# A change to a kernel

A Trainium2 kernel in raw Bass. Each change is traced through the code before it is run; then its result is given, and at the end why.

## The inputs

From the reference program:

~~~python
D_MODEL = 1024
BATCH = 1
SEQ = 256
DEPTH = 2
GRID_W = 64
ROPE_THETA = 10000.0
Q_BLOCK = 128
EPS = 1e-6
GQA_HEADS = 8
GQA_KV_HEADS = 2
GQA_GROUP = GQA_HEADS // GQA_KV_HEADS
GQA_HEAD_DIM = D_MODEL // 16
GQA_Q_W = GQA_HEADS * GQA_HEAD_DIM
GQA_KV_W = GQA_KV_HEADS * GQA_HEAD_DIM
MLA_HEADS = 8
MLA_NOPE_DIM = D_MODEL // 16
MLA_ROPE_DIM = D_MODEL // 32
MLA_V_DIM = D_MODEL // 16
MLA_QK_DIM = MLA_NOPE_DIM + MLA_ROPE_DIM
MLA_Q_RANK = (3 * D_MODEL) // 8
MLA_KV_RANK = D_MODEL // 4
MLA_OUT_W = MLA_HEADS * MLA_V_DIM
D_FF = 4 * D_MODEL
SPLIT_SIZES = (GQA_Q_W, GQA_KV_W, GQA_KV_W, MLA_Q_RANK, MLA_KV_RANK, MLA_ROPE_DIM, 2 * D_MODEL)
IN_W = sum(SPLIT_SIZES)
SPLIT_POINTS = [int(v) for v in np.cumsum(SPLIT_SIZES)[:-1]]
CHUNK = 64
RET_HEADS = 4
RET_DK = 64
RET_DV = 64
RET_THETA = 10000.0
DIFF_HEADS = 4
DIFF_DK = 64
DIFF_DV = 2 * DIFF_DK
ROPE_THETA_2 = 500000.0
ROPE_DIMS = DIFF_DK // 4
GLA_HEADS = 4
GLA_DK = 32
GLA_DV = 64
GLA_RANK = 16
N_GROUPS = 8
def setup_inputs(seed=0):
    out = dict(first_inputs(seed))
    for name, value in second_inputs(seed + 1).items():
        if name != "x":
            out[name + "_2"] = value
    return out
def setup_inputs(seed=0):
    import zlib
    import numpy as np
    out = dict(_drawn_inputs(seed))
    spreads = {}
    factors = {'b_mod_2': 2.992,
     'norm1_g_2': 8.0,
     'norm2_g_2': 5.113,
     'ret_norm_g_2': 8.0,
     'diff_q_g_2': 8.0,
     'diff_k_g_2': 8.0,
     'lam_q1_2': 8.0,
     'lam_k1_2': 8.0,
     'lam_q2_2': 8.0,
     'lam_k2_2': 8.0,
     'diff_sub_g_2': 8.0,
     'gla_w_a2_2': 3.653,
     'gla_b_a_2': 8.0,
     'gla_norm_g_2': 8.0,
     'router_b_2': 3.259}
    for name, (base, spread) in spreads.items():
        noise = np.random.default_rng([zlib.crc32(name.encode()), seed]).standard_normal(out[name].shape)
        drawn = base * np.exp(spread * noise) if base else spread * noise
        out[name] = jnp.asarray(drawn.astype(out[name].dtype))
    for name, factor in factors.items():
        out[name] = (out[name] * factor).astype(out[name].dtype)
    return out
~~~

## The kernel

This version passes the check below. Parts that the changes do not touch are left out, as marked.

~~~python
import math
from contextlib import ExitStack
import numpy as np
import concourse.bass as bass
from concourse import mybir
F32 = mybir.dt.float32
I32 = mybir.dt.int32
U32 = mybir.dt.uint32
ALU = mybir.AluOpType
ACT = mybir.ActivationFunctionType
AX = mybir.AxisListType
DEPTH = 2
# ... lines 13 to 46 left out
class Queue:
    def __init__(self, sem, eng):
        self.sem, self.eng, self.n, self.seen = sem, eng, 0, {}
    def wait(self, *waits):
        for sem, v in flat(waits):
            if self.seen.get(id(sem), 0) < v:
                self.eng.wait_ge(sem, v)
                self.seen[id(sem)] = v
    def do(self, fn, *waits):
        if self.eng is not None:
            self.wait(*waits)
            fn(self.eng).then_inc(self.sem, 1)
        self.n += 1
        return (self.sem, self.n)
    def seq(self, fn, *waits):
        return self.do(fn, self.last(), *waits)
    def last(self):
        return (self.sem, self.n) if self.n else None
# ... lines 65 to 82 left out
def build(nc, d, out):
    with ExitStack() as ctx:
        def sb(name, n, dt=F32):
            return ctx.enter_context(nc.sbuf_tensor("t_" + name, [128, n], dt))
        def sem(name):
            return ctx.enter_context(nc.semaphore(name))
        ring = sb("ring", NSLOT * SLOT)
        X = sb("x", 2048)
# ... lines 91 to 94 left out
        growA = sb("growa", 1024)
        growB = sb("growb", 1024)
# ... lines 97 to 103 left out
        iota = sb("iota", 128)
        tri = sb("tri", 128)
        pow2 = sb("pow2", 32)
# ... lines 107 to 113 left out
        small = sb("small", 512)
        posi = sb("posi", 2, I32)
        idx8 = sb("idx8", 16, U32)
        flags = sb("flags", 34, I32)
        AR = sb("arena", ARENA)
        PS = ctx.enter_context(nc.psum_tensor("ps", [128, 8, 512], F32))
        sems = [sem(n) for n in ("s_vec", "s_act", "s_pe", "s_pool")]
        osems = [sem(n) for n in ("s_vec_more", "s_act_more", "s_pe_more")]
        s_const, s_const2 = sem("s_const"), sem("s_const2")
# ... lines 123 to 128 stand in the diff
            more = [VO, AO, TO]
            regs = [eng.alloc_register(f"{me}_flag{i}") for i in range(3)] if me in "VAT" else None
            def dma(dst, src, s, value, *waits):
                if S.eng is not None:
                    S.wait(*waits)
                    S.eng.dma_start(dst, src).then_inc(s, 16)
                return (s, value)
            def fv(t, off, *dims):
                n = int(np.prod(dims))
                ap = t[:, off:off + n]
                if len(dims) == 2:
                    ap = ap.rearrange("p (a b) -> p a b", a=dims[0])
                elif len(dims) == 3:
                    ap = ap.rearrange("p (a b c) -> p a b c", a=dims[0], b=dims[1])
                elif len(dims) == 4:
                    ap = ap.rearrange("p (a b c e) -> p a b c e", a=dims[0], b=dims[1], c=dims[2])
                return ap
# ... lines 146 to 156 stand in the diff
                for dst, src in ((ropeA, "k_ropea"), (ropeB, "k_ropeb"), (r1, "v_r1"), (ones, "k_ones"),
                                 (iota, "k_iota"), (tri, "k_tri"), (pow2, "k_pow2"), (rb, "v_rb"),
                                 (dmask, "k_dmask"), (gmask, "k_gmask"), (rmask, "k_rmask"), (trig, "k_freq"),
                                 (posi, "v_pos")):
                    n += 16
                    dma(dst[:, :], d[src], s_const2, n)
                n += 16
                return dma(fv(rw, 0, 8, 32), d["router_w_2"].rearrange("(k p) n -> p k n", p=128), s_const2, n)
# ... lines 165 to 168 left out
            def load(pieces):
# ... lines 170 to 172 left out
                for src, o, dims, stride in pieces:
# ... lines 174 to 177 left out
                    tok = dma(dst, src, s_slot[i], counts[i], s.free)
# ... lines 179 to 200 left out
            def mm(e, o, l, r, first, last, **kw):
                return e.matmul(o, l, r, start=first, stop=last, **kw)
            def group(bank, cols, pairs, *waits, parts=slice(0, 128)):
                def fn(e):
                    n = len(pairs)
                    for i, (l, r) in enumerate(pairs):
                        ins = mm(e, bank.ap[parts, cols[0]:cols[1]], l, r, i == 0, i == n - 1)
# ... lines 208 to 229 left out
            def rstd(ss, n, off, inv, *waits):
                o = small[:, off:off + n]
                t = V.seq(lambda e: e.tensor_scalar(o, ss, inv, EPS, ALU.mult, ALU.add), *waits)
                return G.seq(lambda e: e.tensor_tensor(o, o, half[:, 0:n], ALU.pow), t, CONST)
            def everyone():
                return [q.last() for q in (V, A, T, G)]
            banks, upper = Banks(list(range(8))), Banks([4, 5, 6, 7])
            def norm_to_T(gain, shift, xtiles, *waits, mid=None):
                x3, xn3 = fv(X, 0, 2, 1024), fv(XN, 0, 2, 1024)
                done, xtoks = [], {}
                for t in range(2):
# ... lines 241 to 250 stand in the diff
                                                       ALU.pow), v, CONST)
                    v = V.do(lambda e: e.tensor_scalar(xn3[:, t, :], x3[:, t, :], small[:, o + 3:o + 4], None,
                                                       ALU.mult), g, a, V.last())
                    if t and mid:
                        mid(done)
                    for j in range(2):
# ... lines 257 to 262 left out
                        if shift is None or j == 0:
                            tok = V.do(lambda e: e.tensor_tensor(
                                dst, b4, bc(gain[:, 4 * j:4 * j + 4].unsqueeze(2), [128, 4, 128]), ALU.mult),
                                p, waits)
                            b.free = [tok]
                            if shift is not None:
                                tok = V.seq(lambda e: e.tensor_tensor(
                                    dst, dst, bc(shift[:, 4 * j:4 * j + 4].unsqueeze(2), [128, 4, 128]), ALU.add))
# ... lines 271 to 281 left out
            def silu_factor(dst, src, n, *waits):
                a = A.seq(lambda e: e.activation(dst, src, ACT.Exp, scale=-1.0), *waits)
                V.seq(lambda e: e.tensor_scalar(dst, dst, 1.0, None, ALU.add), a)
                return V.seq(lambda e: e.reciprocal(dst, dst))
            cact = small[:, 400:408]
            c_col = cv[:, CV["c"]:CV["c"] + 8]
            silu_factor(small[:, 408:416], c_col, 8, CONST)
            V.seq(lambda e: e.tensor_tensor(cact, c_col, small[:, 408:416], ALU.mult))
# ... lines 290 to 310 left out
            def residual(bk, row, normed, ready, *waits):
                x3 = fv(X, 0, 2, 1024)
                def tile(t):
                    o = 16 + 8 * t
                    r = None
                    if normed:
                        for h in range(2):
                            a = A.do(lambda e: e.activation(fv(XN, 512 * (2 * t + h), 512), bk[2 * t + h].ap,
                                                            ACT.Square, scale=1.0 / 32,
                                                            accum_out=small[:, o + h:o + h + 1]), ready[t], waits)
                        v = V.seq(lambda e: e.tensor_scalar(small[:, o + 2:o + 3], small[:, o:o + 1],
                                                            small[:, o + 1:o + 2], EPS, ALU.add, ALU.add), a)
                        r = G.seq(lambda e: e.tensor_tensor(small[:, o + 3:o + 4], small[:, o + 2:o + 3],
                                                            half[:, 0:1], ALU.pow), v)
                    for h in range(2):
                        b = bk[2 * t + h]
                        tmp = fv(XN, 512 * (2 * t + h), 512)
                        if normed:
                            v = V.do(lambda e: e.scalar_tensor_tensor(
                                tmp, b.ap, small[:, o + 3:o + 4], row[:, h * 512:h * 512 + 512], ALU.mult, ALU.mult),
# ... lines 331 to 338 left out
            def first_part(dst, w, c0, n, ready, phase):
                s, wt, tok = load_cols(w, c0, n)
                b = upper.take()
                p = group(b, (0, n), [(ut[:, k, 0:128], wt[:, k, :]) for k in range(8)], tok, ready)
                x = evac(dst[:, 0, c0:c0 + n], b.ap[:, 0:n], p, phase, eng=A)
                b.free = [x]
                part[c0] = (s, wt, tok, x)
            def project(dst, w, cols, ready, phase=(), between={}):
                toks = []
                for c0, n in cols:
# ... lines 349 to 362 left out
            def read_flags(*waits):
                if regs:
                    q = [q for q in (V, A, T) if q.eng is not None][0]
                    q.wait(*waits)
                    for i in range(2):
                        eng.reg_load(regs[i], flags[0:1, i:i + 1])
            def when_more(e_, r, body):
                before = [q.last() for q in more]
# ... lines 371 to 378 left out
                if r == 1:
                    eng.reg_alu(regs[2], regs[e_ // 16], 1 << (e_ % 16), ALU.bitwise_and)
                    guard = eng.If_cmp(regs[2], 0, "IS_GT")
                else:
                    eng.reg_load(regs[2], flags[0:1, 2 + e_:3 + e_])
# ... lines 384 to 387 left out
                if own[0].n > n0[i]:
                    with eng.Else():
                        own[0].wait(before[i])
                        eng.sem_inc(own[0].sem, own[0].n - n0[i])
                own[0].seen, main[0].seen = seen
            def small_load(dst, src, *waits):
                i = misc[0] % 12
                misc[0] += 1
                return dma(dst, src, s_misc[i], 16 * ((misc[0] + 11) // 12), *waits)
            def rowb(t, off, n, shape):
                ap = t[:, off:off + n]
                for _ in range(len(shape) - 2):
                    ap = ap.unsqueeze(1)
                return bc(ap, shape)
            def angles(*waits):
                pf = small[:, 124:126]
# ... lines 404 to 408 left out
                V.seq(lambda e: e.tensor_tensor(ang, bc(pf.unsqueeze(2), [128, 2, 40]), fv(trig, 0, 2, 40), ALU.mult))
# ... lines 410 to 420 left out
                V.seq(lambda e: e.tensor_scalar(R4[:, 1, :, :], ang, math.pi / 2, None, ALU.add))
                rint(N4, R4, inv, MAGIC)
                for part in (TWO_PI_HI, TWO_PI_LO):
                    V.seq(lambda e, part=part: e.scalar_tensor_tensor(
# ... lines 425 to 431 stand in the diff
                ph = everyone()
                z = fv(AR, 0, 2, 1440)
                R = norm_to_T(cv[:, CV["pre_mix", l]:CV["pre_mix", l] + 8], None, xtiles, CONST, ph_ut,
                              mid=lambda r: first_part(z, d["w_in"][l], 0, 512, r, ph))
                ph = everyone()
# ... lines 437 to 446 left out
                Zt = project(z, d["w_in"][l], [(0, 512), (512, 512), (1024, 416)], R, ph)
                if l == 0:
                    CONST2 = load_constants()
                negb = small[:, 32:48]
                bg = CV["b_gate", l]
                vnb = V.seq(lambda e: e.tensor_scalar(negb, cv[:, bg:bg + 16], -1.0, None, ALU.mult), ph)
                gexp = []
                for c in range(4):
                    s, wt, tok = load_cols(d["w_in"][l], 1440 + 512 * c, 512)
                    for j in range(2):
# ... lines 457 to 461 left out
                        for jj in range(2):
                            m = 4 * c + 2 * j + jj
                            a = A.do(lambda e, b=b, jj=jj, m=m: e.activation(
                                gT[:, m, :], b.ap[:, 256 * jj:256 * jj + 256], ACT.Exp, scale=-1.0,
                                bias=negb[:, m:m + 1]), p, ph, vnb)
# ... lines 467 to 474 left out
                st = fv(small, 64, 2, 12)
                V.seq(lambda e: e.tensor_reduce(st[:, :, 0:10], t1.rearrange("p t (h d) -> p t h d", d=64), AX.X, ALU.add))
# ... lines 477 to 485 left out
                g = G.seq(lambda e: e.tensor_tensor(small[:, 64:88], small[:, 64:88], half[:, 0:24], ALU.pow), v)
                z4 = z[:, :, 0:640].rearrange("p t (h d) -> p t h d", d=64)
                V.seq(lambda e: e.tensor_tensor(z4, z4, bc(st[:, :, 0:10].unsqueeze(3), [128, 2, 10, 64]), ALU.mult), g)
# ... lines 489 to 493 left out
                V.seq(lambda e: e.tensor_tensor(t14, z4, bc(cosA.unsqueeze(2), [128, 2, 10, 64]), ALU.mult))
                for t in range(2):
# ... lines 496 to 498 left out
                    for f in range(2):
                        V.seq(lambda e, z5=z5, o5=o5, s5=s5, f=f: e.tensor_tensor(
                            o5[:, :, :, f, :], z5[:, :, :, 1 - f, :],
                            bc(s5[:, :, f, :].unsqueeze(1), [128, 10, 2, 16]), ALU.mult))
                vq = V.seq(lambda e: e.tensor_tensor(z[:, :, 0:640], t1, t2, ALU.add))
                for kv in range(2):
                    vk = V.seq(lambda e, kv=kv: e.tensor_copy(
                        kd[:, :, kv, :, :], bc(z[:, :, 512 + 64 * kv:576 + 64 * kv].unsqueeze(2), [128, 2, 2, 64])))
                def gate_share(m, n):
                    V.seq(lambda e: e.tensor_scalar(gT[:, m:m + n, :], gT[:, m:m + n, :], 1.0, None, ALU.add),
                          gexp[m // 4])
                    V.seq(lambda e: e.reciprocal(gT[:, m:m + n, :], gT[:, m:m + n, :]))
# ... lines 511 to 516 left out
                def rope_b(x4, tmp, nh, *waits, ts=(0, 1)):
# ... lines 518 to 520 left out
                    V.seq(lambda e: e.tensor_tensor(ta[:, sl], x4[:, sl], bc(cosB[:, sl, :].unsqueeze(2),
                                                                             [128, len(ts), nh, 32]), ALU.mult), *waits)
                    for t in ts:
                        for b2 in range(2):
                            for f in range(2):
                                o, i = 16 * b2 + 8 * f, 16 * b2 + 8 * (1 - f)
                                V.seq(lambda e, t=t, o=o, i=i: e.tensor_tensor(
                                    tb[:, t, :, o:o + 8], x4[:, t, :, i:i + 8],
                                    bc(sinB[:, t, o:o + 8].unsqueeze(1), [128, nh, 8]), ALU.mult))
                    return V.seq(lambda e: e.tensor_tensor(x4[:, sl], ta[:, sl], tb[:, sl], ALU.add))
                vkr = rope_b(z[:, :, 1408:1440].unsqueeze(2), SC, 1)
                V.seq(lambda e: e.tensor_copy(kc[:, 0, :, 64:96], bc(z[:, 0, 1408:1440].unsqueeze(1), [128, 8, 32])))
                vkc = V.seq(lambda e: e.tensor_copy(kc[:, 1, :, 64:96], bc(z[:, 1, 1408:1440].unsqueeze(1), [128, 8, 32])))
# ... lines 534 to 599 left out
                def attn_a(h, mla, turned_):
# ... lines 601 to 614 left out
                    P = P2.take()
                    for t in range(2):
                        a = A.do(lambda e, t=t: e.activation(P.ap[:, t, :], s3[:, t, :], ACT.Exp, scale=scale,
                                                             bias=small[:, o + 2 + t:o + 3 + t],
                                                             accum_out=small[:, o + 4 + t:o + 5 + t]), v, P.free, start)
# ... lines 620 to 675 left out
                gr = small_load(growA[:, :], bc(d["post_mix_g"][l:l + 1, :], [128, 1024]), ph)
# ... lines 677 to 686 left out
                xtiles = residual(bk, growA, True, ready, gr)
                if stop == ("mix", l):
                    break
                ph = everyone()
# ... lines 691 to 699 left out
                R = norm_to_T(cv[:, CV["pre_ffn", l]:CV["pre_ffn", l] + 8], None, xtiles, T.last(), mid=first_up)
                ph = everyone()
# ... lines 702 to 739 left out
                for c in range(8):
# ... lines 741 to 749 left out
                    if c == 4:
                        gr = small_load(growA[:, :], bc(d["post_ffn_g"][l:l + 1, :], [128, 1024]), start)
# ... lines 752 to 757 left out
                xtiles, ph_ut = residual(bk, growA, True, ready, gr), T.last()
# ... lines 759 to 761 left out
            for l in range(DEPTH):
                if stop and stop[0] in ("mix", "ffn"):
                    break
                ph = everyone()
                lam_init = 0.8 - 0.6 * math.exp(-0.3 * l)
                mc = 48 * l
                Ac = small[:, 128:144]
                V.seq(lambda e: e.scalar_tensor_tensor(Ac[:, 0:8], modc[:, mc + 8:mc + 16], 1.0,
                                                       cv[:, CV["norm1", l]:CV["norm1", l] + 8], ALU.add, ALU.mult), ph)
                v = V.seq(lambda e: e.scalar_tensor_tensor(Ac[:, 8:16], modc[:, mc + 32:mc + 40], 1.0,
                                                           cv[:, CV["norm2", l]:CV["norm2", l] + 8], ALU.add, ALU.mult))
                rr2 = small_load(r2[:, :], d["v_r2"][l], ph)
# ... lines 774 to 780 stand in the diff
                S1 = SA + 4608
                gq, gk = fv(AR, SA, 256), fv(AR, SA + 256, 256)
                E8, Q8 = fv(AR, SA + 512, 8, 256), fv(AR, SA + 2560, 8, 256)
                lam = small[:, 144:152]
                neglam = lam[:, 5:6]
                dd = z2[:, :, 1024:2048]
                d4 = dd.rearrange("p t (h d) -> p t h d", d=64)
                rr, rT = fv(XN, 0, 2, 512), fv(XN, 1024, 4, 256)
                got = {}
                def gate_diag(c0, tmp):
                    dg = fv(AR, tmp, 8, 128)
                    return V.seq(lambda e: e.tensor_tensor(dg, bc(ident[:, :].unsqueeze(1), [128, 8, 128]),
                                                        bc(modc[:, c0:c0 + 8].unsqueeze(2), [128, 8, 128]), ALU.mult),
                              ph)
                def gate_row(dst, tmp, v):
                    for n in range(2):
                        b = banks.take()
                        p = group(b, (0, 512), [(ones[:, 0:128], fv(AR, tmp + 512 * n, 512))], v)
                        b.free = [evac(dst[:, 512 * n:512 * n + 512], b.ap, p, ph, eng=A)]
                    return p
                def rotate(xa, xb, oa, ob, tmps, cos, sin, shape, *waits):
                    for o, x, c in ((tmps[0], xa, cos), (tmps[1], xb, sin), (tmps[2], xa, sin), (tmps[3], xb, cos)):
                        V.seq(lambda e, o=o, x=x, c=c: e.tensor_tensor(o, x, bc(c.unsqueeze(2), shape), ALU.mult), *waits)
                    V.seq(lambda e: e.tensor_tensor(oa, tmps[0], tmps[1], ALU.subtract))
                    return V.seq(lambda e: e.tensor_tensor(ob, tmps[2], tmps[3], ALU.add))
                def silu_gate(g, tmp, x):
                    silu_factor(tmp, g, 0, x, V.last())
                    return V.seq(lambda e: e.tensor_tensor(g, g, tmp, ALU.mult))
                def gla_prep(x):
# ... lines 810 to 812 left out
                    p = turn([(b.ap[:, w * 256 + t * 128:w * 256 + t * 128 + 128],
                               z2[:, t, 2560 + 128 * w:2688 + 128 * w], 128) for w in range(2) for t in range(2)],
                             b.free, x)
                    evac(gq, b.ap[:, 0:256], p, ph, eng=A, scale=32 ** -0.5)
                    b.free = [evac(gk, b.ap[:, 256:512], p, ph, eng=A)]
                    b = banks.take()
                    p = turn([(b.ap[0:16, t * 128:t * 128 + 128], z2[:, t, 3072:3088], 128) for t in range(2)], b.free)
                    x = evac(gaT, b.ap[0:16, 0:256], p, ph, eng=A)
# ... lines 821 to 824 left out
                    v = V.seq(lambda e: e.tensor_scalar(la, b.ap[:, 0:256], cv[:, gb:gb + 1], None, ALU.add), p, ph)
# ... lines 826 to 833 left out
                    for i, w in enumerate((64, 32, 16, 8, 4, 2, 1, 128)):
                        g3 = GG.rearrange("p (n w) -> p n w", w=2 * w)
                        o3 = E8[:, i, :].rearrange("p (n w) -> p n w", w=2 * w)
                        V.seq(lambda e, g3=g3, o3=o3, w=w: e.tensor_tensor(
                            o3, g3, bc(g3[:, :, w - 1:w], [128, 128 // w, 2 * w]), ALU.subtract))
# ... lines 839 to 841 left out
                    V.seq(lambda e: e.tensor_tensor(Q8, E8, bc(gq.unsqueeze(1), [128, 8, 256]), ALU.mult), a)
                    V.seq(lambda e: e.tensor_tensor(E8, E8, bc(gk.unsqueeze(1), [128, 8, 256]), ALU.mult))
                    got["gla"] = silu_gate(z2[:, :, 3088:3344], fv(AR, S1, 2, 256), x)
                def ret_rotate(x):
                    x5 = z2[:, :, 0:512].rearrange("p t (h f q) -> p t h f q", f=2, q=32)
                    o5 = rr.rearrange("p t (h f q) -> p t h f q", f=2, q=32)
# ... lines 848 to 857 stand in the diff
                        p = turn([(b.ap[:, i * 256 + t * 128:i * 256 + t * 128 + 128],
                                   rr[:, t, (2 * j + i) * 128:(2 * j + i) * 128 + 128], 128)
# ... lines 860 to 865 stand in the diff
                            xl, r2[:, R2[a_]:R2[a_] + 64], r2[:, R2[b_]:R2[b_] + 64], 1.0, 0.0, ALU.mult, ALU.add,
                            lam[:, i:i + 1]), rr2)
                    a = A.seq(lambda e: e.activation(lam[:, 2:4], lam[:, 0:2], ACT.Exp), v)
                    V.seq(lambda e: e.tensor_tensor(lam[:, 4:5], lam[:, 3:4], lam[:, 2:3], ALU.subtract), a)
                    V.seq(lambda e: e.tensor_scalar(neglam, lam[:, 4:5], -lam_init, None, ALU.add))
# ... lines 871 to 878 stand in the diff
                    v = V.seq(lambda e: e.tensor_reduce(ss.rearrange("p (t h) -> p t h", t=2),
                                                        sq.rearrange("p t (h d) -> p t h d", d=64), AX.X, ALU.add))
                    g = rstd(ss, 32, 280, 1.0 / 64, v)
                    r3 = small[:, 280:312].rearrange("p (t h) -> p t h", t=2)
                    V.seq(lambda e: e.tensor_tensor(d4, d4, bc(r3.unsqueeze(3), [128, 2, 16, 64]), ALU.mult), g)
                    for i, nm in enumerate(("dq", "dk")):
                        V.seq(lambda e, i=i, nm=nm: e.tensor_tensor(
                            d4[:, :, 8 * i:8 * i + 8, :], d4[:, :, 8 * i:8 * i + 8, :],
                            rowb(r2, R2[nm], 64, [128, 2, 8, 64]), ALU.mult))
# ... lines 888 to 897 stand in the diff
                    ss = small[:, 160:160 + 2 * H]
                    v = V.seq(lambda e: e.tensor_reduce(ss.rearrange("p (t h) -> p t h", t=2),
                                                        tmp.rearrange("p t (h d) -> p t h d", d=D), AX.X, ALU.add))
                    return rstd(ss, 2 * H, 200, 1.0 / D, v)
                def head_norm(off, H, D, gain, tmp, gate, x):
# ... lines 903 to 905 left out
                    r3 = small[:, 200:200 + 2 * H].rearrange("p (t h) -> p t h", t=2)
                    V.seq(lambda e: e.tensor_tensor(s4, s4, bc(r3.unsqueeze(3), [128, 2, H, D]), ALU.mult), g)
# ... lines 908 to 912 left out
                PA = Turn([fv(AR, S1 + 384 * i, 384) for i in range(3)])
                PB = Turn([fv(AR, S1 + 1152 + 384 * i, 384) for i in range(2)])
                aT2 = Turn([fv(AR, S1 + 1920 + 384 * i, 384) for i in range(2)])
                sc6 = Turn([fv(AR, S1 + 512 * i, 512) for i in range(6)])
                W4 = [fv(AR, MX + o, 384) for o in (256, 640, 1280, 1664)]
# ... lines 918 to 920 left out
                def ret_scores():
                    ws = []
                    for h in range(4):
# ... lines 924 to 930 left out
                        p = T.do(fn, b.free, got["rT"])
                        v = V.do(lambda e: e.tensor_tensor(W4[h], b.ap[:, 0:384], rmask[:, 384 * h:384 * h + 384],
                                                           ALU.mult), p, got["rowA"], got["rowB"])
# ... lines 934 to 936 left out
                def ret_out(ws):
                    for h, v in enumerate(ws):
                        w = W4[h]
                        vv = [z2[:, t, 512 + 64 * h:576 + 64 * h] for t in range(2)]
# ... lines 941 to 948 left out
                def diff_t(h):
                    b = bQ.take()
                    p = turn([(b.ap[:, w * 256 + t * 128:w * 256 + t * 128 + 128],
                               dd[:, t, 512 * w + 128 * h:512 * w + 128 * h + 128], 128)
                              for w in range(2) for t in range(2)], b.free, got["diff"])
# ... lines 954 to 957 left out
                def diff_a(h, qk, x):
                    ps = (PA.take(), PB.take())
                    o = 320 + 16 * (h % 2)
                    for c in range(2):
# ... lines 962 to 968 left out
                        for t, (c0, c1) in enumerate(low):
                            v = V.do(lambda e: e.tensor_tensor_reduce(
                                ps[c].ap[:, c0:c1], b.ap[:, c0:c1], dmask[:, c0:c1], 1.0, -3.0e38, ALU.add, ALU.max,
                                small[:, o + 2 * c + t:o + 2 * c + t + 1]), p, ps[c].free, V.last())
                        b.free = [v]
                    qk.free = [p]
                    v = V.seq(lambda e: e.tensor_scalar(small[:, o + 4:o + 8], small[:, o:o + 4], -0.125, None, ALU.mult))
                    for c in range(2):
                        for t, (c0, c1) in enumerate(low):
                            i = 2 * c + t
                            a = A.do(lambda e: e.activation(
                                ps[c].ap[:, c0:c1], ps[c].ap[:, c0:c1], ACT.Exp, scale=0.125,
                                bias=small[:, o + 4 + i:o + 5 + i], accum_out=small[:, o + 8 + i:o + 9 + i]), v)
                    return ps, a, o
                def diff_n(ps, a, o):
                    V.seq(lambda e: e.reciprocal(small[:, o + 12:o + 16], small[:, o + 8:o + 12]), a)
                    V.seq(lambda e: e.tensor_scalar(small[:, o + 14:o + 16], small[:, o + 14:o + 16], neglam, None,
                                                    ALU.mult))
                    for t, (c0, c1) in enumerate(low):
                        V.seq(lambda e: e.tensor_scalar(
                            ps[0].ap[:, c0:c1], ps[0].ap[:, c0:c1], small[:, o + 12 + t:o + 13 + t], None, ALU.mult))
                        v = V.seq(lambda e: e.scalar_tensor_tensor(
                            ps[0].ap[:, c0:c1], ps[1].ap[:, c0:c1], small[:, o + 14 + t:o + 15 + t], ps[0].ap[:, c0:c1],
# ... lines 992 to 1003 left out
                def diff_b(h, at, x):
                    vv = [z2[:, t, 2048 + 128 * h:2176 + 128 * h] for t in range(2)]
# ... lines 1006 to 1071 left out
                def gla_out(t, lv, pair, res, first):
                    cross = len(lv) == 1
                    def fn(e):
                        for i in range(len(lv)):
                            for j in range(2):
                                h = 2 * pair + j
                                last = cross or (t == 0 and lv[i] == 7)
                                ins = mm(e, og.ap[:, 256 * t + 64 * h:256 * t + 64 * h + 64],
                                         res[j][0].ap[:, 128 * i:128 * i + 128],
                                         z2[:, 0 if cross else t, 2816 + 64 * h:2880 + 64 * h],
                                         first and i == 0 and j == 0, last, skip_group_check=True)
# ... lines 1083 to 1092 left out
                for i, it in enumerate(items):
# ... lines 1094 to 1098 left out
                    if i == 2:
                        r3 = small[:, 200:208].rearrange("p (t h) -> p t h", t=2)
                        V.seq(lambda e: e.tensor_tensor(ds4, ds4, bc(r3.unsqueeze(3), [128, 2, 4, 128]), ALU.mult), g)
# ... lines 1102 to 1115 left out
                vgo = head_norm(768, 4, 64, R2["gla"], fv(XN, 1024, 2, 256), z2[:, :, 3088:3344], x)
# ... lines 1117 to 1134 left out
                xtiles = residual(bk, growA, False, ready)
                if stop == ("b2mix", l):
                    break
                ph = everyone()
                R = norm_to_T(Ac[:, 8:16], modc[:, mc + 24:mc + 32], xtiles, T.last())
                start = everyone()
                acc = fv(AR, 0, 2, 1024)
                gates = fv(AR, 2048, 2, 32)
                sc = fv(AR, 2112, 2, 32)
                bi = fv(AR, 2176, 2, 32)
                t0, t1_ = fv(AR, 2240, 2, 32), fv(AR, 2304, 2, 32)
                p8, m8, w8 = fv(AR, 2368, 6, 2, 8), fv(AR, 2464, 2, 8), fv(AR, 2480, 2, 8)
                xf = fv(AR, 2496, 16)
                ws_ = fv(AR, 2512, 16)
# ... lines 1149 to 1152 left out
                silu_factor(sc, b.ap[:, 0:64].rearrange("p (t e) -> p t e", t=2), 0, p, start)
                b.free = [V.last()]
# ... lines 1155 to 1161 left out
                V.seq(lambda e: e.tensor_tensor(bi, sc, bc(rb[:, :].unsqueeze(1), [128, 2, 32]), ALU.add))
                b4 = bi.rearrange("p t (g e) -> p t g e", e=4)
                for i, (x_, y_) in enumerate(((0, 1), (2, 3), (0, 2), (1, 3), (0, 3), (1, 2))):
# ... lines 1165 to 1169 left out
                for t in range(2):
                    V.seq(lambda e, t=t: e.max(m8[:, t, :], p8[:, 0, t, :]))
                    V.seq(lambda e, t=t: e.max_index(idx8[:, 8 * t:8 * t + 8], m8[:, t, :], p8[:, 0, t, :]))
                    V.seq(lambda e, t=t: e.tensor_copy(xf[:, t:t + 1], idx8[:, 8 * t:8 * t + 1]))
                    V.seq(lambda e, t=t: e.tensor_scalar(xf[:, t:t + 1], xf[:, t:t + 1], 4.0, None, ALU.mult))
                    V.seq(lambda e, t=t: e.tensor_scalar(t0[:, t, :], iota[:, 0:32], xf[:, t:t + 1], 0.0, ALU.subtract,
                                                         ALU.is_ge))
                    V.seq(lambda e, t=t: e.tensor_scalar(t1_[:, t, :], iota[:, 0:32], xf[:, t:t + 1], 3.0, ALU.subtract,
                                                         ALU.is_le))
                V.seq(lambda e: e.tensor_tensor(t0, t0, t1_, ALU.mult))
                V.seq(lambda e: e.tensor_tensor(bi, bi, t0, ALU.mult))
# ... lines 1181 to 1203 stand in the diff
                    mm(e, b.ap[:, 32:64], ones[:, 0:128], sel[:, 0, :], True, False)
                    mm(e, b.ap[:, 32:64], tri[:, :], sel[:, 1, :], False, True)
# ... lines 1206 to 1226 stand in the diff
                turns[0], turns[1] = 0, NSLOT + 1
                SG = Turn([fv(AR, M0, 2, 2, 64)])
                SS = Turn([fv(AR, M0 + 256 + 256 * i, 2, 128) for i in range(2)])
                XG = Turn([fv(AR, M0 + 768 + 1024 * i, 8, 2, 64) for i in range(2)])
# ... lines 1231 to 1243 left out
                def pick(e_, r, t, sg, ss):
                    return (lambda e: e.tensor_scalar(sg[:, t, :], iota[:, 0:64], rk4[:, r, t, e_:e_ + 1], None,
                                                      ALU.is_equal),
                            lambda e: e.tensor_scalar(ss[:, t, :], iota[:, :], rk4[:, r, t, e_:e_ + 1],
                                                      gates[:, t, e_:e_ + 1], ALU.is_equal, ALU.mult))
# ... lines 1249 to 1280 left out
                def scatter(st_, y, first, last):
                    def fn(e):
                        for t, n in ((0, 0), (1, 1), (1, 0), (0, 1)):
                            ins = mm(e, held[2 * t + n].ap, st_[64 * n:64 * n + 64, 128 * t:128 * t + 128],
                                     y[64 * n:64 * n + 64, :], first, last, skip_group_check=True)
# ... lines 1286 to 1289 left out
                def s_pick(e_):
                    sg, ss = SG.take(), (SS.take(), SS.take())
                    vs = []
                    for i in range(2):
                        for t in range(2):
                            f1, f2 = pick(e_ + i, 0, t, sg.ap[:, :, i, :], ss[i].ap)
                            V.do(f1, sg.free, start)
                            v = V.do(f2, ss[i].free, start)
                        vs.append(v)
                    xg = XG.take()
                    return sg, ss, vs, xg, xg.free
# ... lines 1301 to 1324 left out
                def silu_mul(VQ, AQ, ex, h, *waits):
                    a = AQ.do(lambda e: e.activation(ex, bH.ap[:, 0:256], ACT.Exp, scale=-1.0), *waits)
                    VQ.seq(lambda e: e.tensor_scalar(ex, ex, 1.0, None, ALU.add), a)
                    VQ.seq(lambda e: e.reciprocal(ex, ex))
                    VQ.seq(lambda e: e.tensor_tensor(ex, ex, bH.ap[:, 0:256], ALU.mult))
                    return VQ.seq(lambda e: e.tensor_tensor(h, ex, bH.ap[:, 256:512], ALU.mult))
                def others():
                    return [q.last() for q in more]
                picks, xs_, sts, hid = {0: s_pick(0)}, {}, {}, {}
# ... lines 1334 to 1339 stand in the diff
                    p = T.do(turned(bT.ap, lambda i: h.ap[:, 128 * i:128 * i + 128]), bT.free, hv)
                    h.free = [p]
                    ht = HT.take()
                    x = A.do(copied(ht.ap, bT.ap[:, 0:256]), p, ht.free, start)
                    bT.free = [x]
                    j, i = (e_ + 1) // 2 + 1, (e_ + 1) % 2
                    if j in picks:
                        xs_[j] = s_gather(picks[j], i)
# ... lines 1348 to 1352 left out
                    if j in picks:
                        sts[2 * j + i] = s_turn_st(picks[j], i)
                    ps = T.do(scatter(st_.ap, y.ap, first, last), yx, stx, hstart)
                    y.free, st_.free = [ps], [ps]
                    sd.free = [p]
                    def more_down(r):
# ... lines 1359 to 1362 left out
                        if r < 3:
                            when_more(e_, r + 1, more_down)
                    when_more(e_, 1, more_down)
                    for x_ in (sd, bY, y):
                        x_.free = x_.free + others()
                for e_ in range(32):
                    sw, wg, tg = load_two(d["w_gate_2"][l, e_], d["w_up_2"][l, e_], 0)
                    su, wu, tu = load_two(d["w_gate_2"][l, e_], d["w_up_2"][l, e_], 512)
                    if e_ > 0 and e_ % 2 == 0 and e_ + 2 < 32:
                        picks[e_ // 2 + 1] = s_pick(e_ + 2)
                    (xg, xx), st_ = xs_[e_ // 2], sts.pop(e_)
                    xa = xg.ap[:, :, e_ % 2, :]
                    T.do(product(xa, wg, 0), tg, bH.free, xx)
# ... lines 1376 to 1387 stand in the diff
                        finish(e_ - 1, e_ == 1, False)
                    def more_up(r):
                        now = [everyone(), others()]
                        for t in range(2):
                            f1, f2 = pick(e_, r, t, oSG, oSS)
# ... lines 1393 to 1403 left out
                        if r < 3:
                            when_more(e_, r + 1, more_up)
                    when_more(e_, 1, more_up)
# ... lines 1407 to 1409 left out
                xtiles = residual(held, growB, False, [T.last()] * 2, others(), everyone())
# ... lines 1411 to 1413 left out
            fin = [f() for f in xtiles]
            dma(out[0].rearrange("(t p) n -> p t n", p=128), fv(X, 0, 2, 1024), s_out, 16, fin)
# ... lines 1416 to 1433 left out
def constants():
    f = np.float32
    P = np.arange(128)
# ... lines 1437 to 1460 left out
    for i, w in enumerate((64, 32, 16, 8, 4, 2, 1)):
# ... lines 1462 to 1483 left out
def layouts(a):
    o = {}
    col = lambda v: np.ascontiguousarray(v.reshape(-1, 128).T)
    cols = []
    for key in ("pre_mix_g", "q_a_norm_g", "kv_a_norm_g", "b_gate", "pre_ffn_g", "norm1_g_2", "norm2_g_2",
                "gla_b_a_2", "b_mod_2"):
        for l in range(DEPTH):
            cols.append(col(a[key][l]))
    cols.append(col(a["c_2"][0]))
    o["v_cols"] = np.concatenate(cols, 1)
# ... lines 1494 to 1518 left out
~~~

## The check

Each version is built for the chip and then run in the instruction-level simulator with its race detector on. The run must end, and the outputs must be finite and agree with the reference within bounds. A version can fail by a data race, a semaphore race, a deadlock, NaN or inf, wrong values, a read of memory that it has not written, or a refusal by the build. The simulator fills memory that was never written with NaN and refuses most reads of bytes that still belong to an earlier tile. The race detector takes semaphore waits and drains, with what follows from them, as order. Queue order serves between TensorE's matmuls and transposes, except in the row-tile case below; on another engine it does not order a compute instruction's write after an earlier compute instruction's read, whatever the distance. It also counts as data races, when nothing orders them, two engines on one PSUM bank and 32-partition quadrant, reads included; two matmuls from different row tiles of one tiling mode into one bank and quadrant; and two Pool instructions in which different Q7 cores both read or both write the same 16 partitions, the cores being counted from each operand's start partition. A wait on an engine's compute instruction covers its earlier compute instructions. Most reads of SBUF or PSUM bytes last written under another tensor's name are refused, padding included.

## Change 1, to the kernel above

~~~diff
--- before.py
+++ after.py
@@ -123,6 +123,7 @@
         s_slot = [sem(f"s_slot{i}") for i in range(NSLOT + 1)]
         s_misc = [sem(f"s_misc{i}") for i in range(12)]
         s_out = sem("s_out")
+        s_x = [sem("s_x0"), sem("s_x1")]
         def walk(me, eng):
             V, A, T, G, S = (Queue(s, eng if n == me else None) for n, s in zip("VATGS", sems + [None]))
             VO, AO, TO = (Queue(s, eng if n == me else None) for n, s in zip("VAT", osems))
@@ -146,11 +147,10 @@
             def bc(ap, shape):
                 return ap.to_broadcast(shape)
             nconst = 0
+            XLOAD = [dma(fv(X, 1024 * t, 1024), d["x"][0, 128 * t:128 * t + 128, :], s_x[t], 16) for t in range(2)]
             for dst, src in ((half, "k_half"), (ident, "k_ident"), (cv, "v_cols")):
                 nconst += 16
                 dma(dst[:, :], d[src], s_const, nconst)
-            nconst += 16
-            dma(fv(X, 0, 2, 1024), d["x"][0].rearrange("(t p) n -> p t n", p=128), s_const, nconst)
             CONST = (s_const, nconst)
             def load_constants():
                 n = 0
@@ -241,10 +241,10 @@
                     o = 4 * t
                     xtoks[t] = xtiles[t]()
                     a = A.do(lambda e: e.activation(xn3[:, t, 0:512], x3[:, t, 0:512], ACT.Square, scale=1.0 / 32,
-                                                    accum_out=small[:, o:o + 1]), xtoks[t], waits)
+                                                    accum_out=small[:, o:o + 1]), xtoks[t])
                     v = V.do(lambda e: e.tensor_tensor_reduce(xn3[:, t, 512:1024], x3[:, t, 512:1024],
                                                               x3[:, t, 512:1024], 1.0 / 1024, 0.0, ALU.mult, ALU.add,
-                                                              small[:, o + 1:o + 2]), xtoks[t], waits)
+                                                              small[:, o + 1:o + 2]), xtoks[t])
                     v = V.seq(lambda e: e.tensor_scalar(small[:, o + 2:o + 3], small[:, o:o + 1], small[:, o + 1:o + 2],
                                                         EPS, ALU.add, ALU.add), a)
                     g = G.do(lambda e: e.tensor_tensor(small[:, o + 3:o + 4], small[:, o + 2:o + 3], half[:, 0:1],
@@ -425,7 +425,7 @@
                         fv(XN, 320, 160), fv(XN, 480, 160), -part, fv(XN, 320, 160), ALU.mult, ALU.add))
                 v = V.seq(lambda e: e.tensor_scalar(R4, R4, 3.1415925, -3.1415925, ALU.min, ALU.max))
                 A.seq(lambda e: e.activation(trig[:, :], fv(XN, 320, 160), ACT.Sin), v)
-            xtiles, ph_ut = [lambda: CONST, lambda: CONST], None
+            xtiles, ph_ut = [lambda: XLOAD[0], lambda: XLOAD[1]], None
             stop = d.get("stop")
             mod_done = [0]
             for l in range(DEPTH):
@@ -774,7 +774,7 @@
                 wa = small_load(wa2[0:16, :], d["gla_w_a2_2"][l], ph)
                 z2 = fv(AR, 0, 2, 3344)
                 R = norm_to_T(Ac[:, 0:8], modc[:, mc:mc + 8], xtiles, ph, v,
-                              mid=lambda r: first_part(z2, d["w_in_2"][l], 2560, 512, r, ph))
+                              mid=lambda r: first_part(z2, d["w_in_2"][l], 1024, 512, r, ph))
                 ph = everyone()
                 MX, SA = 6688, 8736
                 mixed = fv(AR, MX, 2, 1024)
@@ -848,10 +848,9 @@
                     got["rr"] = rotate(x5[:, :, :, 0, :], x5[:, :, :, 1, :], o5[:, :, :, 0, :], o5[:, :, :, 1, :],
                                        [fv(AR, S1 + 512 * i, 2, 8, 32) for i in range(4)],
                                        cos3[:, :, 0:32], sin3[:, :, 0:32], [128, 2, 8, 32], x, xn_free)
-                def ret_gate(x):
-                    silu_gate(z2[:, :, 768:1024], fv(AR, S1, 2, 256), x)
-                    gate_diag(mc + 16, MX)
-                    got["dg"] = gate_diag(mc + 40, MX + 1024)
+                def gate_rows(x):
+                    got["rowA"] = gate_row(growA, MX, got["dg"])
+                    got["rowB"] = gate_row(growB, MX + 1024, got["dg"])
                 def ret_turn(x):
                     for j in range(2):
                         b = banks.take()
@@ -860,6 +859,9 @@
                                   for i in range(2) for t in range(2)], b.free, got["rr"])
                         got["rT"] = evac(fv(XN, 1024 + 512 * j, 512), b.ap, p, xn_free, eng=A)
                         b.free = [got["rT"]]
+                    silu_gate(z2[:, :, 768:1024], fv(AR, S1, 2, 256), x)
+                    gate_diag(mc + 16, MX)
+                    got["dg"] = gate_diag(mc + 40, MX + 1024)
                     xl = fv(AR, S1, 64)
                     for i, (a_, b_) in enumerate((("lq1", "lk1"), ("lq2", "lk2"))):
                         v = V.seq(lambda e, i=i, a_=a_, b_=b_: e.tensor_tensor_reduce(
@@ -871,8 +873,6 @@
                     V.seq(lambda e: e.tensor_scalar(r2[:, R2["sub"]:R2["sub"] + 128], r2[:, R2["sub"]:R2["sub"] + 128],
                                                     1.0 - lam_init, None, ALU.mult))
                 def diff_prep(x):
-                    got["rowA"] = gate_row(growA, MX, got["dg"])
-                    got["rowB"] = gate_row(growB, MX + 1024, got["dg"])
                     sq = fv(AR, S1, 2, 1024)
                     V.seq(lambda e: e.tensor_tensor(sq, dd, dd, ALU.mult), x)
                     ss = small[:, 240:272]
@@ -888,10 +888,10 @@
                     got["diff"] = rotate(d4[:, :, :, 0:8], d4[:, :, :, 8:16], d4[:, :, :, 0:8], d4[:, :, :, 8:16],
                                          [fv(AR, S1 + 256 * i, 2, 16, 8) for i in range(4)],
                                          cos3[:, :, 32:40], sin3[:, :, 32:40], [128, 2, 16, 8])
-                cols = [(2560, 512), (3072, 272), (0, 512), (512, 512), (1024, 512), (1536, 512), (2048, 512)]
+                cols = [(1024, 512), (1536, 512), (2560, 512), (3072, 272), (0, 512), (512, 512), (2048, 512)]
                 xn_free = T.last()
                 zt = project(z2, d["w_in_2"][l], cols, R, ph,
-                             {3072: gla_prep, 0: ret_rotate, 512: ret_gate, 1024: ret_turn, 1536: diff_prep})
+                             {1536: diff_prep, 3072: gla_prep, 0: ret_rotate, 512: ret_turn, 2048: gate_rows})
                 def norm_squares(off, H, D, tmp, x):
                     src = mixed[:, :, off:off + H * D]
                     V.seq(lambda e: e.tensor_tensor(tmp, src, src, ALU.mult), x)
@@ -1181,23 +1181,17 @@
                 V.seq(lambda e: e.tensor_scalar(t0, t0, 3.0e38, -3.0e38, ALU.mult, ALU.add))
                 V.seq(lambda e: e.tensor_tensor(bi, bi, t0, ALU.add))
                 for t in range(2):
-                    V.seq(lambda e, t=t: e.max(m8[:, t, :], bi[:, t, :]))
+                    V.do(lambda e, t=t: e.max(m8[:, t, :], bi[:, t, :]), V.last() if t == 0 else None)
+                for t in range(2):
                     V.seq(lambda e, t=t: e.max_index(idx8[:, 8 * t:8 * t + 8], m8[:, t, :], bi[:, t, :]))
-                    V.seq(lambda e, t=t: e.tensor_copy(xf[:, 2 * t:2 * t + 2], idx8[:, 8 * t:8 * t + 2]))
-                    for i, o in enumerate((t0, t1_)):
-                        V.seq(lambda e, t=t, i=i, o=o: e.tensor_scalar(o[:, t, :], iota[:, 0:32],
-                                                                       xf[:, 2 * t + i:2 * t + i + 1], None, ALU.is_equal))
-                        V.seq(lambda e, t=t, i=i, o=o: e.tensor_tensor_reduce(
-                            o[:, t, :], o[:, t, :], sc[:, t, :], 1.0, 0.0, ALU.mult, ALU.add,
-                            ws_[:, 2 * t + i:2 * t + i + 1]))
-                w22 = ws_[:, 0:4].rearrange("p (t i) -> p t i", t=2)
-                V.seq(lambda e: e.tensor_reduce(ws_[:, 4:6], w22, AX.X, ALU.add))
-                V.seq(lambda e: e.reciprocal(ws_[:, 6:8], ws_[:, 4:6]))
-                V.seq(lambda e: e.tensor_tensor(gates, t0, t1_, ALU.add))
-                V.seq(lambda e: e.tensor_tensor(gates, gates, bc(ws_[:, 6:8].unsqueeze(2), [128, 2, 32]), ALU.mult))
+                V.seq(lambda e: e.tensor_copy(xf[:, 0:16], idx8[:, 0:16]))
                 sel, rk4, cnt = fv(AR, 2528, 2, 32), fv(AR, 2592, 4, 2, 32), fv(AR, 2848, 32)
                 fl = fv(AR, 2880, 34)
-                v = V.seq(lambda e: e.tensor_scalar(sel, gates, 0.0, None, ALU.is_gt))
+                x8 = xf.rearrange("p (t n) -> p t n", t=2)
+                for i, o in enumerate((t0, t1_)):
+                    V.do(lambda e: e.tensor_tensor(o, bc(iota[:, 0:32].unsqueeze(1), [128, 2, 32]),
+                                                   bc(x8[:, :, i:i + 1], [128, 2, 32]), ALU.is_equal), V.last())
+                v = V.seq(lambda e: e.tensor_tensor(sel, t0, t1_, ALU.add))
                 b = banks.take()
                 def fn(e):
                     mm(e, b.ap[:, 0:32], tri[:, :], sel[:, 0, :], True, True)
@@ -1206,21 +1200,16 @@
                     mm(e, b.ap[:, 64:96], ones[:, 0:128], sel[:, 0, :], True, False)
                     return mm(e, b.ap[:, 64:96], ones[:, 0:128], sel[:, 1, :], False, True)
                 p = T.do(fn, b.free, v)
-                V.seq(lambda e: e.tensor_copy(cnt, b.ap[:, 64:96]), p)
+                V.seq(lambda e: e.tensor_tensor(gates, sel, sc, ALU.mult))
+                V.seq(lambda e: e.tensor_reduce(ws_[:, 4:6], gates, AX.X, ALU.add))
+                V.seq(lambda e: e.reciprocal(ws_[:, 6:8], ws_[:, 4:6]))
+                V.seq(lambda e: e.tensor_tensor(gates, gates, bc(ws_[:, 6:8].unsqueeze(2), [128, 2, 32]), ALU.mult))
                 V.seq(lambda e: e.tensor_scalar(rk4[:, 0, :, :], b.ap[:, 0:64].rearrange("p (t e) -> p t e", t=2),
-                                                1.0, None, ALU.add))
+                                                1.0, None, ALU.add), p)
+                V.do(lambda e: e.tensor_copy(cnt, b.ap[:, 64:96]))
                 b.free = [V.last()]
                 V.seq(lambda e: e.tensor_tensor(rk4[:, 0, :, :], rk4[:, 0, :, :], sel, ALU.mult))
                 V.seq(lambda e: e.tensor_scalar(rk4[:, 0, :, :], rk4[:, 0, :, :], -1.0, None, ALU.add))
-                for r in range(1, 4):
-                    V.seq(lambda e: e.tensor_scalar(rk4[:, r, :, :], rk4[:, 0, :, :], -64.0 * r, None, ALU.add))
-                V.seq(lambda e: e.tensor_scalar(fl[:, 2:34], cnt, 64.0, None, ALU.is_gt))
-                V.seq(lambda e: e.tensor_tensor(fl[:, 2:34], fl[:, 2:34], pow2[:, :], ALU.mult))
-                V.seq(lambda e: e.tensor_reduce(fl[:, 0:2], fl[:, 2:34].rearrange("p (a b) -> p a b", a=2), AX.X,
-                                                ALU.add))
-                V.seq(lambda e: e.tensor_copy(fl[:, 2:34], cnt))
-                v = V.seq(lambda e: e.tensor_copy(flags[:, :], fl))
-                read_flags(v)
                 start = everyone()
                 M0 = 3072
                 slots[NSLOT].free = everyone()
@@ -1334,6 +1323,15 @@
                 s_gather(picks[0], 0)
                 xs_[0] = s_gather(picks[0], 1)
                 sts[0], sts[1] = s_turn_st(picks[0], 0), s_turn_st(picks[0], 1)
+                for r in range(1, 4):
+                    V.seq(lambda e: e.tensor_scalar(rk4[:, r, :, :], rk4[:, 0, :, :], -64.0 * r, None, ALU.add))
+                V.seq(lambda e: e.tensor_scalar(fl[:, 2:34], cnt, 64.0, None, ALU.is_gt))
+                V.seq(lambda e: e.tensor_tensor(fl[:, 2:34], fl[:, 2:34], pow2[:, :], ALU.mult))
+                V.seq(lambda e: e.tensor_reduce(fl[:, 0:2], fl[:, 2:34].rearrange("p (a b) -> p a b", a=2), AX.X,
+                                                ALU.add))
+                V.seq(lambda e: e.tensor_copy(fl[:, 2:34], cnt))
+                v = V.seq(lambda e: e.tensor_copy(flags[:, :], fl))
+                read_flags(v)
                 def finish(e_, first, last):
                     (h, hv), (st_, stx) = hid.pop(e_)
                     sd, wd, td = load_rows(d["w_down_2"][l, e_], 0, 4)
@@ -1376,12 +1374,13 @@
                     p = T.do(product(xa, wu, 1), tu)
                     if e_ % 2:
                         xg.free = [p]
+                    if e_ == 0:
+                        picks[1] = s_pick(2)
                     ex, h = EX.take(), HH.take()
                     v = silu_mul(V, A, ex.ap, h.ap, p, ex.free, h.free, start)
                     bH.free, ex.free = [v], [v]
                     hid[e_] = ((h, v), st_)
                     if e_ == 0:
-                        picks[1] = s_pick(2)
                         xs_[1] = s_gather(picks[1], 0)
                         sts[2] = s_turn_st(picks[1], 0)
                     else:
~~~

### Trace

1. The diff, hunk by hunk.
 a. `s_x`: two new semaphores.
 b. `XLOAD`: X arrives as two [128,1024] DMAs on `s_x[0]`, `s_x[1]`. The X load leaves `s_const`, so `nconst` ends at 48.
 c. `norm_to_T`: the two square-sums on A and V drop `waits`. Touches XN and small[0:8].
 d. The first `xtiles` become `XLOAD[t]`.
 e. Second stack: `first_part` takes column 1024 instead of 2560.
 f. `ret_gate` becomes `gate_rows`. The gate and diagonals move into `ret_turn`. `diff_prep` loses the gate rows.
 g. `cols` is reordered, and so is the `between` table.
 h. Router: two maxima, two max_index, one copy, then batched one-hots; gate normalisation moves behind the rank matmuls.
 i. The r=1..3 ranks, `fl`, `flags` and `read_flags` move below the first gathers.
 j. `picks[1] = s_pick(2)` moves ahead of `silu_mul`.

2. X load. `fv(X, 1024 * t, 1024)` is X[:, 0:1024] and X[:, 1024:2048]; the sources are rows 0:128 and 128:256, each [128,1024]. Each semaphore has one DMA of 16 and is waited at 16, so no other increment can meet the wait. `CONST` is (s_const, 48) after three loads, which matches.

3. Did anything lean on `CONST` for ident or half? G's pow still waits `v, CONST`; V's scaling waits `g, a`; the transposes need V's scaled xn3. The chain v → g → CONST therefore covers ident before T reads it. The gain multiply keeps `p, waits`. This closes for the first call.

4. Dropped `waits` in later calls: can A's `ACT.Square` write xn3[:, t, 0:512] over a live read? `xtoks[t] = xtiles[t]()` runs `residual`'s tile first, and that tile uses XN[512*(2t+h)] as `tmp`, after `ready[t]`. Its returned token should be the V addition that consumes `tmp`; that end is among lines left out. Tensor engine readers of XN come before the matmuls behind `ready`. The printed lines show no gap, and small[0:8] is apart from the tile's 16+8t.

5. `first_part` at 1024 writes z2[:, 0, 1024:1536], and `cols` now begins with 1024, so `part[1024]` is met first, as 2560 was before. `diff_prep` fires at 1536, when both halves of `dd` (1024:2048) have been projected. The token's make-up is in lines 349 to 362, left out; the old order also ran 1024 then 1536 with this token.

6. New order of the `between` work: old was gla_prep, ret_rotate, ret_gate, ret_turn, diff_prep. New is diff_prep (1536), gla_prep (3072), ret_rotate (0), ret_turn (512), gate_rows (2048). `diff_prep` moves from last to first, so every wait it inherited on V from earlier functions has to be listed.

7. Inputs of `diff_prep`. `dd`: waits x. `small[:, 240:272]` is written by its own reduce. `half` inside `rstd`: G waits CONST. `cos3`, `sin3`: trig was made by A in `angles`, and V's `ph = everyone()` wait covers an earlier A. The remaining input is `rowb(r2, R2[nm], 64, [128, 2, 8, 64])`, the dq and dk gains in r2.

8. Who writes r2? `rr2 = small_load(r2[:, :], d["v_r2"][l], ph)`, a DMA on one of the twelve `s_misc`. Who waits on `rr2`? The only printed wait is in `ret_turn`: `lam[:, i:i + 1]), rr2)`. In the old order `ret_turn` ran at column 1024, before `diff_prep` at 1536, so V had already waited for the load and needed no wait in `diff_prep`. Now `ret_turn` runs at column 512, the sixth of seven, while `diff_prep` runs at the second.

9. Does another wait stand between? After `rr2` come `wa`, `norm_to_T(..., ph, v)`, `ph = everyone()` and `project`. `v` is the Ac computation, issued before the load. `everyone()` lists only V, A, T, G queues, not DMA semaphores. In `diff_prep` the waits are `x`, `v` of the reduce and `g` of the rstd; the two gain multiplies are `V.seq` with only V's last token. `rstd` waits on t and CONST. All lines of `diff_prep` are printed. `project`'s hidden lines are shared with the first stack and receive `tok`, R, ph and the dictionary, none of them `rr2`.

10. Could another DMA's token imply it? The weight loads on the same queue carry `s_slot` semaphores. The Trainium skill's DMA page states that two DMAs through the same engine or queue are not ordered, and that only the full completion count shows that data has landed. So the wait on a weight slot, or on `wa` under another `s_misc`, does not order r2. Nothing orders the DMA write of r2 against V's read at l = 0, or again at l = 1. The load may well land first in simulated time, as `norm_to_T` and two of the seven column blocks stand between, so values may be right; the missing order remains.

11. The other moved pieces. `gate_rows` at 2048 reads `got["dg"]` set at 512, and T's turn comes before `ret_scores`, which waits rowA and rowB. `silu_gate` inside `ret_turn` gets x of column 512 and waits `V.last()`, so its A write into S1 follows the rotation. xl is written at S1 by `V.seq` afterwards. Where gla_prep's la, GG and gaT lie is in left-out lines, so their overlap with diff_prep's S1 scratch cannot be judged.

12. Router. `V.do` for t = 1 of `e.max` reads bi, already waited for, and writes the other half of m8; `max_index` is `V.seq`. xf[0:16] gets all 16 indices, and `x8[:, :, i:i + 1]` gives [128,2,1], broadcast to 32. t0 and t1_ are distinct outputs, and the second `V.do` waits `V.last()`. `sel` is t0 + t1_, and gates = sel*sc normalised, the same sum as before. `V.do(tensor_copy(cnt, ...))` follows a `V.seq` that waited p, with different outputs.

13. Late flags: `picks[0]` uses only r = 0, and `rk4[:, 1..3]` is written before the loop's `when_more`. `read_flags(v)` precedes every `reg_load` use. fl ends at 2914, below M0 = 3072. `s_pick(2)` earlier still waits `sg.free` and `ss.free`; nothing breaks in the printed lines.

14. Weighing. The unordered read of r2 by the Vector engine in `diff_prep` against the r2 load is on every schedule, in the first layer of the second stack; it comes ahead of anything else doubtful. Since the data probably arrives in time, the forecast is that the race detector will stop it there, rather than NaN or a read of unwritten memory.

Verdict before the run: it fails with a data race (chance of passing: 5 in 100).

### Result

The version passed the check.

## Why change 1 passed

A near version failed with a data race:

~~~text
RaceCondition: Single-core race (core 0)
READ(t_arena) without proper synchronization with prior op WRITE(t_arena) which is DVE instruction #900, but this READ is only synchronized with DVE instructions through #899.
Prior Instruction I-2829 : DVE TensorTensor wait:S[s_vec]>=861 out=[dt.float32@t_arena_set+2528:[[17200, 128], [1, 64]]] in=[dt.float32@t_arena_set+2240:[[17200, 128], [1, 64]], dt.float32@t_arena_set+2304:[[17200, 128], [1, 64]]] op=AluOpType.add  update:S[s_vec]++1
[cut]
~~~

From that version to this one:

~~~diff
--- before.py
+++ after.py
@@ -1201,5 +1201,5 @@
                     return mm(e, b.ap[:, 64:96], ones[:, 0:128], sel[:, 1, :], False, True)
                 p = T.do(fn, b.free, v)
-                V.do(lambda e: e.tensor_tensor(gates, sel, sc, ALU.mult))
+                V.seq(lambda e: e.tensor_tensor(gates, sel, sc, ALU.mult))
                 V.seq(lambda e: e.tensor_reduce(ws_[:, 4:6], gates, AX.X, ALU.add))
                 V.seq(lambda e: e.reciprocal(ws_[:, 6:8], ws_[:, 4:6]))
~~~

One place where a small slip breaks the change is the new `V.seq(lambda e: e.tensor_tensor(gates, sel, sc, ALU.mult))`. It reads `sel` straight after the Vector add that writes it. T waits for that add through `v`; V waits for T's `p` only later, at the `rk4` line. `V.seq` supplies the missing wait through `self.last()`.

The near version used `V.do` with no wait there. Its message names a Vector add with output at +2528 and inputs at +2240 and +2304: exactly `sel`, `t0`, `t1_`. The read was ordered only through #899, the write is #900. The message, which is cut, does not show the reader; the differing line makes it the `gates` multiply. Rule: queue order on the Vector engine does not order a read after a write. The Trainium skill's Vector engine page says likewise that the DRAIN does not make a same-engine read-after-write safe.

The r2 gains in `diff_prep` were not reported. Likely reason: column 1024's weight DMA is issued after the r2 load on the same queue, and V reaches `x` through T's wait for that weight; the detector probably counts the earlier DMA as covered. No message shows this. The DMA page says that completion is not FIFO per issuing engine in general, and names the first DMA's own completion semaphore as the order to rely on, so the pass does not settle r2 on a chip (not run).

The trace in hindsight. Steps 10 and 14 went wrong. The observation of steps 8 and 9 holds: the only printed wait for `rr2` is in `ret_turn`, which now runs after `diff_prep`. Step 10 then applied the chip's DMA completion rule as if the detector used it, and step 14 called the race present "on every schedule". The check's own wording, that a wait on an engine's compute instruction covers its earlier compute instructions, says nothing of DMAs, so it left open whether the detector lets a later load's wait cover the r2 load. Step 9's list of waits also rests on the body of `project`, which is not printed.

Step 12 passed over the line that mattered: "gates = sel*sc normalised, the same sum as before" checks the arithmetic and not the token. The printed `V.seq`, with `p` waited only at `rk4`, shows that this one call carries the order, as the near version's run confirms.

To carry over. When Vector work is moved between a producer and the first wait for another engine, check that the first moved reader waits for the producer itself. Keep apart what the race detector counts as order for DMAs on one queue and what the chip guarantees.
